# A change to a kernel

A Trainium2 kernel in Tile. Each change is traced through the code before it is run; then its result is given, and at the end why.

## The inputs

From the reference program:

~~~python
D_MODEL = 1024
BATCH = 1
SEQ = 512
DEPTH = 1
N_META = 16
POOL_WIDTH = D_MODEL // 2
POOL_WINDOWS = (2, 4, 8, 16)
POOL_GROUP = POOL_WIDTH // len(POOL_WINDOWS)
N_HEADS = 8
HEAD_DIM = 64
ATTN_WIDTH = N_HEADS * HEAD_DIM
Q_BLOCK = 128
RMS_EPS = 1e-6
IN_SIZES = (POOL_WIDTH, POOL_WIDTH, ATTN_WIDTH, ATTN_WIDTH, ATTN_WIDTH, ATTN_WIDTH, N_HEADS, D_MODEL, D_MODEL)
N_IN = 2 * POOL_WIDTH + 4 * ATTN_WIDTH + N_HEADS + 2 * D_MODEL
CHUNK = 64
TOKEN_BLOCK = 128
EPS = 1e-6
SB_HEADS = 8
SB_HEAD_DIM = 64
SB_WIDTH = SB_HEADS * SB_HEAD_DIM
MLA_HEADS = 8
MLA_NOPE_DIM = 64
MLA_ROPE_DIM = 32
MLA_QK_DIM = MLA_NOPE_DIM + MLA_ROPE_DIM
MLA_V_DIM = 64
MLA_Q_RANK = 384
MLA_KV_RANK = 256
MLA_WIDTH = MLA_HEADS * MLA_V_DIM
ROPE_THETA = 10000.0
MIX_WIDTH = SB_WIDTH + MLA_WIDTH
IN_SPLITS = (SB_WIDTH, 2 * SB_WIDTH, 3 * SB_WIDTH,
             3 * SB_WIDTH + MLA_Q_RANK,
             3 * SB_WIDTH + MLA_Q_RANK + MLA_KV_RANK)
PEER_HEADS = 8
PEER_N_KEYS = 128
def setup_inputs(seed=0):
    out = dict(first_inputs(seed))
    for name, value in second_inputs(seed + 1).items():
        if name != "x":
            out[name + "_2"] = value
    return out
def setup_inputs(seed=0):
    import zlib
    import numpy as np
    out = dict(_drawn_inputs(seed))
    spreads = {}
    factors = {'norm_g': 5.179,
     'attn_norm_2': 2.85,
     'cq_norm_2': 5.763,
     'ckv_norm_2': 3.749,
     'q_norm_2': 5.486,
     'k_norm_2': 6.265,
     'sb_out_norm_2': 5.436,
     'mla_out_norm_2': 5.411,
     'ffn_norm_2': 8.0,
     'peer_w_q_2': 5.318,
     'peer_sub_keys_2': 5.292,
     'peer_u_2': 5.856,
     'peer_v_2': 5.298}
    for name, (base, spread) in spreads.items():
        noise = np.random.default_rng([zlib.crc32(name.encode()), seed]).standard_normal(out[name].shape)
        drawn = base * np.exp(spread * noise) if base else spread * noise
        out[name] = __import__('jax').numpy.asarray(drawn.astype(out[name].dtype))
    for name, factor in factors.items():
        out[name] = (out[name] * factor).astype(out[name].dtype)
    return out
~~~

## The kernel

This version passes the check below. Parts that the changes do not touch are left out, as marked.

~~~python
import math
from contextlib import ExitStack
import numpy as np
import concourse.bass as bass
import concourse.tile as tile
from concourse import mybir
from concourse._compat import with_exitstack
F32 = mybir.dt.float32
F32R = mybir.dt.float32r
BF16 = mybir.dt.bfloat16
I32 = mybir.dt.int32
F16 = mybir.dt.float16
# ... lines 13 to 16 left out
PSUM = bass.MemoryType.PSUM
T = 512
TT = 4
D = 1024
KD = 8
NM = 16
H = 8
# ... lines 24 to 27 left out
INV_FREQ = [float(np.float32(1.0) / np.float32(10000.0 ** (j * 2.0 / 32.0))) for j in range(16)]
# ... lines 29 to 39 left out
def run_all(*gens):
    gens = [g for g in gens if g is not None]
    while gens:
        for g in list(gens):
            try:
                next(g)
            except StopIteration:
                gens.remove(g)
def drain(g):
    for _ in g:
        pass
@with_exitstack
def hybrid_mla_peer_kernel(ctx: ExitStack, tc: tile.TileContext, x, meta, gains, rows, bforget, wf, w1v, w1u, poolw,
                           wup, wout, pos, w2v, w2u, wcq, wckv, wuq, wukv, wo, wpq, skT, uT, peer_u, peer_v, out, stop=None):
    nc = tc.nc
    V, S, G, PE = nc.vector, nc.scalar, nc.gpsimd, nc.tensor
    glob = ctx.enter_context(tc.tile_pool(name="glob", bufs=1))
    scr = ctx.enter_context(tc.tile_pool(name="scr", bufs=1, space=bass.MemoryType.DRAM))
    strm_stack = ctx.enter_context(ExitStack())
    px = ctx.enter_context(tc.tile_pool(name="px", bufs=1, side="right"))
    strm = strm_stack.enter_context(tc.tile_pool(name="strm", bufs=2, side="right"))
    small = ctx.enter_context(tc.tile_pool(name="small", bufs=4))
    ps = ctx.enter_context(tc.tile_pool(name="ps", bufs=1, space=PSUM))
    ctx.enter_context(tc.manual_schedule())
    def bank(tag, bufs):
        return ps.tile([128, 512], F32, name=tag, tag=tag, bufs=bufs)
    def mm_bank():
        return bank("mm", 2)
    ident = glob.tile([128, 128], F32, name="ident")
    gain = glob.tile([128, NGAIN], F32, name="gain")
    mhalf = glob.tile([128, 8], F32, name="mhalf")
    bf_t = glob.tile([8, 1], F32, name="bf_t")
    xres = px.tile([128, TT, D], F32, name="xres", tag="xres")
    pA = ctx.enter_context(tc.tile_pool(name="pA", bufs=1))
    strmB = ctx.enter_context(ExitStack())
    pB = strmB.enter_context(tc.tile_pool(name="pB", bufs=1))
# ... lines 76 to 79 left out
    G.memset(ident, 1.0)
    G.affine_select(ident, ident, pattern=[[1, 128]], compare_op=OP.is_equal, fill=0.0, base=0, channel_multiplier=-1)
    G.memset(mhalf, -0.5)
    identb, mask_c, mask_s, mask_k = [pB.tile([128, 128], BF16, name=n) for n in ("identb", "mask_c", "mask_s", "mask_k")]
    junkb = pB.tile([128, D], BF16, name="junkb")
    stream = []
    for arr, n in ((w1v, 4), (w1u, 16), (wup, 4), (wout, 4), (w2v, 2), (w2u, 4), (wcq, 2), (wckv, 2), (wuq, 2), (wukv, 1),
                   (wo, 4), (wpq, 8)):
        for i in range(n):
            stream.append(arr[i])
# ... lines 90 to 100 left out
    def split_next():
        i = st["split"]
        if i < len(stream):
            r, n = raws.pop(i)
            hi = strm.tile([128, 2048], F32R, name="whi", tag="whi")
            lo = strm.tile([128, 2048], F32R, name="wlo", tag="wlo")
            S.activation(hi[:, :n], r[:, :n], AF.Copy)
# ... lines 108 to 110 left out
    def unit(k, n):
        i = st["use"]
        st["use"] += 1
        while st["split"] <= i:
            split_next()
            load_next()
        hi, lo = splits.pop(i)
        pat = "p (k n) -> p k n"
        return (hi[:, :k * n].rearrange(pat, k=k), lo[:, :k * n].rearrange(pat, k=k))
    def ahead():
        if st["split"] <= st["use"]:
            split_next()
            load_next()
    def mm3(o, L, R, start, stop):
        PE.matmul(o, L[0], R[0], start=start, stop=False)
        PE.matmul(o, L[0], R[1], start=False, stop=False)
        PE.matmul(o, L[1], R[0], start=False, stop=stop)
    def split_evac(hi, lo, src):
        S.activation(hi, src, AF.Copy)
        V.tensor_tensor(lo, src, hi.bitcast(F32), op=OP.subtract)
    def row_of(dst, name, eng=None):
        o, w = ROWS[name]
        (eng or nc.scalar).dma_start(dst, rows[:, o:o + w].to_broadcast([dst.shape[0], w]))
# ... lines 134 to 139 left out
    def col_of(pool, src, n, p=128):
        ss = small.tile([128, 1], F32, name="ss", tag="ss")
        S.activation(junkb[:p, :n], src, AF.Square, accum_out=ss[:p])
        return rstd_from_ss(ss[:p], n, p)
    def sel_of(pair, k, sl):
        return (pair[0][:, k, sl], pair[1][:, k, sl])
    def tok(tt):
        return slice(tt * 128, (tt + 1) * 128)
    def t_tile(u, m, rhs, nk, n=512, o=None):
        o = mm_bank() if o is None else o
        for k in range(nk):
            mm3(o[:, :n], sel_of(u, k, slice(m * 128, (m + 1) * 128)), rhs(k), k == 0, k == nk - 1)
        return o
    def mm_group(o, lhs, u, nk, k0=0, total=None):
        total = nk if total is None else total
        for k in range(nk):
            mm3(o, lhs(k0 + k), (u[0][:, k, :], u[1][:, k, :]), k0 + k == 0, k0 + k == total - 1)
    def tr_tile(src, cols, name="mm", bufs=2):
        b = bank(name, bufs)
        for i, c in enumerate(cols):
            PE.transpose(b[:, tok(i)], src[:, c * 128:(c + 1) * 128], ident)
        return b
    def tail(out_tile, a, b, c, tr, ev, after):
        ahead()
# ... lines 164 to 171 left out
    def weave(main, fill, rate):
        due = 0.0
        for _ in main:
            due += rate
            while due >= 1.0:
                next(fill, None)
                due -= 1.0
        for _ in fill:
            pass
# ... lines 181 to 198 left out
    with ExitStack() as c1:
# ... lines 200 to 287 left out
        V.tensor_tensor(wf2[1], wf_t, wf2[0].bitcast(F32), op=OP.subtract)
# ... lines 289 to 302 left out
        hx = lambda k: (hT[0][:, k, :], hT[1][:, k, :])
# ... lines 304 to 349 left out
        S.activation(fa, fa, AF.Exp, scale=-1.0)
        S.activation(fa, fa, AF.Ln, bias=1.0)
        V.tensor_scalar(fz, fz, -1.0, 0.0, op0=OP.mult, op1=OP.max)
        V.tensor_tensor_scan(C, fz, fa, 0.0, op0=OP.add, op1=OP.add)
# ... lines 354 to 359 left out
        for uu in range(2):
# ... lines 361 to 374 left out
        for uu in range(2):
# ... lines 376 to 384 left out
        def half_tile(u, m, rhs, o, part, nk=8):
            for k in range(part * nk // 2, (part + 1) * nk // 2):
                mm3(o, sel_of(u, k, slice(m * 128, (m + 1) * 128)), rhs(k), k == 0, k == nk - 1)
        def fill1():
# ... lines 389 to 404 left out
            for g in range(4):
# ... lines 406 to 410 left out
                while w < 2 << g:
                    w2 = t1([128, 528], "ws", bufs=2)
# ... lines 413 to 444 left out
        scs, sums = {}, {}
# ... lines 446 to 449 left out
        def meta_scores():
            for par in range(2):
                mi = mm_bank()
                pr = slice(64 * par, 64 * par + 64)
# ... lines 454 to 458 left out
        def att_a(qt, g):
            n = 128 * (qt + 1)
            sc = tB([128, 4, 528], "sc", tag="sc")
            sm = small.tile([128, 4], F32, name="sum1", tag="sum1")
# ... lines 463 to 467 left out
            for hh in range(4):
                h = 4 * g + hh
                pr = slice(64 * (h % 2), 64 * (h % 2) + 64)
# ... lines 471 to 474 left out
                V.tensor_tensor_reduce(sc[:, hh, n0:16 + n], s[:, :w], cb[:, h, n0:16 + n], -1.0,
                                       mnm[:, h:h + 1] if qt == 3 else big, op0=OP.add, op1=OP.min,
                                       accum_out=mn2[:, hh:hh + 1])
                S.activation(sc[:, hh, 0:16 + n], sc[:, hh, 0:16 + n], AF.Exp, scale=-1.0,
                             bias=mn2[:, hh:hh + 1], accum_out=sm[:, hh:hh + 1])
                yield
        def att_b(qt, g):
            n = 128 * (qt + 1)
            sc, sm = scs.pop((qt, g)), sums.pop((qt, g))
# ... lines 484 to 492 left out
            av = bank("av", 1)
            for hh in range(4):
                pt = bank("pt", 2)
                for j in range(qt + 1):
                    PE.transpose(pt[:, tok(j)], sc[:, hh, 16 + j * 128:16 + (j + 1) * 128], ident)
                pts = t1([128, 512], "pts", bufs=2)
# ... lines 499 to 506 left out
            zs = zz[:, qt, g * 256:(g + 1) * 256].rearrange("p (h d) -> p h d", h=4)
# ... lines 508 to 510 left out
        def attention1():
            steps = [(qt, g) for qt in range(4) for g in range(2)]
            prev = None
            for s in steps + [None]:
# ... lines 515 to 517 left out
                while done < 2:
                    done = 0
                    for gg in (ga, gb):
                        try:
                            next(gg)
# ... lines 523 to 526 left out
        weave(attention1(), fill1(), 0.45)
# ... lines 528 to 533 left out
        for uu in range(4):
            u = unit(8, 256)
            for m in range(2):
                o = t_tile(u, m, hx, 8)
                if m == 0:
                    ahead()
                S.activation(ga_t[:, 2 * uu + m, :], o, AF.Tanh, scale=0.5)
            c = uu
            b = bank("s" if c % 2 else "pt", 2)
            for tt in range(TT):
                PE.transpose(b[:, tok(tt)], zz[:, tt, c * 128:(c + 1) * 128], ident)
# ... lines 545 to 551 left out
        for uu in range(4):
            u = unit(8, 256)
            up = (u[0][:, 0:4, :], u[1][:, 0:4, :])
            ua = (u[0][:, 4:8, :], u[1][:, 4:8, :])
            for m in range(2):
                d = 2 * uu + m
                o2 = t_tile(ua, m, yax, 4, o=bank("pt", 2))
                o = t_tile(up, m, ypx, 4, o=bank("s", 2))
                if m == 0:
                    ahead()
                m1 = t1([128, 512], "th", bufs=2)
                m2 = t1([128, 512], "pts", bufs=2)
# ... lines 564 to 566 left out
                S.activation(mg[0][:, d, :], m1, AF.Copy, scale=0.5)
                V.scalar_tensor_tensor(mg[1][:, d, :], m1, 0.5, mg[0][:, d, :].bitcast(F32), op0=OP.mult, op1=OP.subtract)
        for tt in range(TT):
            nc.scalar.dma_start(xres[:, tt, :], x[tok(tt), :])
        h2 = (tA([128, 8, T], "h2_hi", F32R, tag="qk"), tA([128, 8, T], "h2_lo", F32R, tag="vz"))
        xs = tA([128, TT, D], "xs", tag="cb")
        sv = tB([128, 4, T], "sv", tag="ut")
        rr = glob.tile([128, TT, 2], F32, name="rr")
        ssq = {tt: small.tile([128, 2, 2], F32, name="ssq", tag="ssq") for tt in range(TT)}
        def add_half(tt, n, a):
            d = xres[:, tt, n * 512:(n + 1) * 512]
            V.tensor_tensor(d, d, a, op=OP.add)
            S.activation(junkb[:, :512], d, AF.Square, accum_out=ssq[tt][:, n, 0:1])
            V.tensor_tensor(d, d, frow[:, n * 512:(n + 1) * 512], op=OP.mult)
            S.activation(junkb[:, :512], d, AF.Square, accum_out=ssq[tt][:, n, 1:2])
        uv2 = []
        def last1(one, acc):
# ... lines 584 to 592 left out
            def c_(tt):
                for n in range(2):
                    sl = slice(n * 512, (n + 1) * 512)
                    V.scalar_tensor_tensor(xs[:, tt, sl], xres[:, tt, sl], rr[:, tt, 1:2], n2row[:, sl],
                                           op0=OP.mult, op1=OP.mult)
            def tr_(tt):
                names = (("mm", 2), ("mm", 2)) if tt % 2 == 0 else (("av", 1), ("mi", 1))
                bks[tt] = [tr_tile(xs[:, tt, :], range(4 * kk, 4 * kk + 4), *names[kk]) for kk in range(2)]
            def ev_(tt):
                for kk in range(2):
                    sl = (slice(None), slice(4 * kk, 4 * kk + 4), tok(tt))
                    split_evac(h2[0][sl], h2[1][sl], bks[tt][kk].rearrange("p (k t) -> p k t", k=4))
            vacc = []
            def after(tt):
                if tt == 0:
                    uv2.append(unit(4, 512))
                vacc.append(bank("s" if tt % 2 else "pt", 2))
                mm_group(vacc[tt][:, :], lambda k: sel_of(h2, k, tok(tt)), uv2[0], 4, 0, 8)
                if tt == 1:
                    ahead()
                if tt < 3:
                    return
                u = unit(4, 512)
                for t in range(TT):
                    mm_group(vacc[t][:, :], lambda k: sel_of(h2, k, tok(t)), u, 4, 4, 8)
                    if t == 0:
                        ahead()
                    S.copy(sv[:, t, :], vacc[t])
            tail(one, lambda tt: add_half(tt, 1, acc[tt]), b_, c_, tr_, ev_, after)
        for _ in tok_proj(lambda k, sl: sel_of(mg, k, sl), lambda tt, a: add_half(tt, 0, a), last1):
            pass
        for tt in range(TT):
            S.activation(xres[:, tt, :], xres[:, tt, :], AF.Copy, scale=rr[:, tt, 0:1])
    if stop == 1:
        for tt in range(TT):
            nc.sync.dma_start(out[tok(tt), :], xres[:, tt, :])
        return
    with ExitStack() as c2:
        p2 = c2.enter_context(tc.tile_pool(name="p2", bufs=1))
        def t2(shape, name, dt=F32, tag=None, bufs=None):
            return p2.tile(shape, dt, name=name, tag=tag or name, bufs=bufs)
# ... lines 634 to 647 stand in the diff
        row_of(mrow, "qk")
        crow = t2([128, 640], "crow")
        row_of(crow, "ckv")
        posf = t2([128, TT], "posf")
        V.tensor_copy(posf, posi)
# ... lines 653 to 659 stand in the diff
        cs = t2([128, 2, TT, 16], "cs")
        rn = t2([128, TT, 16], "rn")
        C1, C2 = 6.28125, 0.0019350051879882812
        C3 = 2.0 * math.pi - C1 - C2
        MAGIC = 12582912.0
        for w in range(2):
            d = cs[:, w]
            V.tensor_scalar(rn, ang, 1.0 / (2.0 * math.pi), 0.25 if w == 0 else 0.0, op0=OP.mult, op1=OP.add)
            V.tensor_scalar(rn, rn, MAGIC, MAGIC, op0=OP.add, op1=OP.subtract)
            V.scalar_tensor_tensor(d, rn, -C1, ang, op0=OP.mult, op1=OP.add)
            V.scalar_tensor_tensor(d, rn, -C2, d, op0=OP.mult, op1=OP.add)
            V.scalar_tensor_tensor(d, rn, -C3, d, op0=OP.mult, op1=OP.add)
            if w == 0:
                V.tensor_scalar(d, d, math.pi / 2.0, None, op0=OP.add)
            V.tensor_scalar(d, d, 3.1415925, -3.1415925, op0=OP.min, op1=OP.max)
# ... lines 675 to 681 stand in the diff
        ck2 = t2([128, 2, 2, T], "ck2", F32R, tag="ck")
        krot = t2([128, TT, 32], "krot")
        sspe = t2([128, TT], "sspe")
        mqk = {}
        def rope_ops(dst, src, tt, heads):
            c = cs[:, 0, tt, :].unsqueeze(1).to_broadcast([128, heads, 16])
            s = cs[:, 1, tt, :].unsqueeze(1).to_broadcast([128, heads, 16])
            ra = t2([128, 8, 16], "ra", bufs=2)[:, :heads]
            rb = t2([128, 8, 16], "rb", bufs=2)[:, :heads]
            a, b = src[:, :, 0:16], src[:, :, 16:32]
            G.tensor_tensor(ra, a, c, op=OP.mult)
            G.tensor_tensor(rb, b, s, op=OP.mult)
            ra2 = t2([128, 8, 16], "ra", bufs=2)[:, :heads]
            rb2 = t2([128, 8, 16], "rb", bufs=2)[:, :heads]
            G.tensor_tensor(ra2, a, s, op=OP.mult)
            G.tensor_tensor(rb2, b, c, op=OP.mult)
            G.tensor_tensor(dst[:, :, 0:16], ra, rb, op=OP.subtract)
            G.tensor_tensor(dst[:, :, 16:32], ra2, rb2, op=OP.add)
        def prep():
            cn = {}
            lat = lambda tt: (lambda k: sel_of(h2, k, tok(tt)))
            def cq_tile(us, tt):
                o = mm_bank()
                mm_group(o[:, :384], lat(tt), us[0], 4, 0, 8)
                if tt == 3:
                    ahead()
                yield
                mm_group(o[:, :384], lat(tt), us[1], 4, 4, 8)
# ... lines 710 to 715 left out
            def ck_tile(us, tt):
                o = mm_bank()
                mm_group(o[:, :288], lat(tt), us[0], 4, 0, 8)
                if tt == 3:
                    ahead()
                yield
                mm_group(o[:, :288], lat(tt), us[1], 4, 4, 8)
                S.activation(junkb[:, :32], o[:, 256:288], AF.Square, accum_out=sspe[:, tt:tt + 1])
# ... lines 724 to 730 left out
            def c_T(which, dst, tt):
                src = cn.pop((which, tt))
                nk = src.shape[1] // 128
                b = tr_tile(src, range(nk))
                split_evac(dst[:, 0, :, tok(tt)], dst[:, 1, :, tok(tt)], b[:, :nk * 128].rearrange("p (k t) -> p k t", k=nk))
                yield
            def uq_half(us, tt, n):
# ... lines 738 to 740 left out
                o = mm_bank()
                mm_group(o[:, :384], lambda k: (cq2[:, 0, k, tok(tt)], cq2[:, 1, k, tok(tt)]), us[n], 3)
# ... lines 743 to 750 left out
            def q_norm(tt):
                q = cn["qn", tt]
                ss8 = small.tile([128, 8], F32, name="ss8", tag="ss8")
                V.tensor_reduce(ss8, cn.pop(("ss", tt)), axis=AX.X, op=OP.add)
# ... lines 755 to 759 left out
            def uk_half(u, tt, n):
# ... lines 761 to 763 left out
                o = mm_bank()
                for k in range(2):
                    mm3(o, (ck2[:, 0, k, tok(tt)], ck2[:, 1, k, tok(tt)]), sel_of(u, k, slice(n * 512, (n + 1) * 512)),
# ... lines 767 to 772 left out
                V.tensor_copy(mv[:, tt, n * 256:(n + 1) * 256].rearrange("p (h d) -> p h d", h=4), ov[:, :, 64:128])
# ... lines 774 to 776 left out
            def k_norm(tt):
                kn = cn["kn", tt]
                ss8 = small.tile([128, 8], F32, name="ss8", tag="ss8")
                V.tensor_reduce(ss8, cn.pop(("ss", tt))[:, :, 0:64], axis=AX.X, op=OP.add)
# ... lines 781 to 787 left out
            def heads_T(which, tt, hg):
                if which not in mqk:
                    mqk[which] = tA([96, 8, T], "m" + which, tag="qk" if which == "qn" else "vz")
                src, dst = cn[which, tt], mqk[which]
                b = mm_bank()
                for hh in range(4):
                    PE.transpose(b[:96, tok(hh)], src[:, 4 * hg + hh, :], ident)
                bv = b[:96, :].rearrange("p (h t) -> p h t", h=4)
                (S.copy if hg else V.tensor_copy)(dst[:, 4 * hg:4 * hg + 4, tok(tt)], bv)
                yield
            us = [unit(4, 384), unit(4, 384)]
            lo_eng["e"] = G
            for tt in range(TT):
                yield from cq_tile(us, tt)
            us = [unit(4, 288), unit(4, 288)]
            for tt in range(TT):
                yield from c_T("q", cq2, tt)
            for tt in range(TT):
                yield from ck_tile(us, tt)
            us = [unit(3, 384), unit(3, 384)]
            for tt in range(TT):
                yield from c_T("k", ck2, tt)
            yield from uq_half(us, 0, 0)
            yield from uq_half(us, 0, 1)
            for tt in range(1, TT):
                if tt == 3:
                    yield from heads_T("qn", 0, 0)
                    yield from heads_T("qn", 0, 1)
                nq = q_norm(tt - 1)
                next(nq)
                yield from uq_half(us, tt, 0)
                if tt == 3:
                    lo_eng["e"] = V
                    ahead()
                yield from nq
                yield from uq_half(us, tt, 1)
            u = unit(2, 1024)
            nq = q_norm(3)
            next(nq)
            yield from heads_T("qn", 1, 0)
            yield from heads_T("qn", 1, 1)
            yield from nq
            yield from heads_T("qn", 2, 0)
            yield from heads_T("qn", 2, 1)
            yield from uk_half(u, 0, 0)
            yield from uk_half(u, 0, 1)
            nk = k_norm(0)
            next(nk)
            yield from heads_T("qn", 3, 0)
            yield from uk_half(u, 1, 0)
            yield from nk
            yield from heads_T("qn", 3, 1)
            yield from uk_half(u, 1, 1)
            for tt in (1, 2, 3):
                nk = k_norm(tt)
                next(nk)
                yield from heads_T("kn", tt - 1, 0)
                if tt < 3:
                    yield from uk_half(u, tt + 1, 0)
                yield from nk
                yield from heads_T("kn", tt - 1, 1)
                if tt < 3:
                    yield from uk_half(u, tt + 1, 1)
                if tt == 2:
                    ahead()
            yield from heads_T("kn", 3, 0)
            yield from heads_T("kn", 3, 1)
        def z_bank(i):
# ... lines 856 to 902 stand in the diff
                    V.tensor_scalar(ms[i][:, :w], zs[i][:, :w], 0.0, None, op0=OP.max)
                    S.activation(es[i][:, :w], es[i][:, :w], AF.Exp, scale=-1.0)
# ... lines 905 to 936 stand in the diff
        row_of(mix, "mix")
        row_of(frow2, "ffn")
        mxs = (tB([128, 4, T], "mxs_hi", F32R, tag="sc"), tB([128, 4, T], "mxs_lo", F32R, tag="sc"))
        mxm = (tB([128, 4, T], "mxm_hi", F32R, tag="ut"), t2([128, 4, T], "mxm_lo", F32R, tag="cq"))
        todo = []
        keep = {}
        def o_norm(src, key, half, dst, tt):
            def n0():
                keep[key] = col_of(p2, src, T)
            def n1():
                V.scalar_tensor_tensor(src, src, keep.pop(key), mix[:, half * 512:(half + 1) * 512], op0=OP.mult, op1=OP.mult)
            def n2():
                b = tr_tile(src, range(4), "mi", 1)
# ... lines 950 to 992 stand in the diff
                        V.reciprocal(rs, sm[qt])
                        V.tensor_tensor(ml.rearrange("p (h d) -> p h d", h=8), av.rearrange("p (h d) -> p h d", h=8),
                                        rs.unsqueeze(2).to_broadcast([128, 8, 64]), op=OP.mult)
                        todo.extend(o_norm(ml, ("m", qt), 1, mxm, qt))
                yield
        for qt in range(TT):
            todo.extend(o_norm(sso[:, qt, :], ("s", qt), 0, mxs, qt))
        cnt = 0
        for _ in ml_attention():
            cnt += 1
            if todo and cnt % 2 == 0:
                todo.pop(0)()
        while len(todo) > 1:
            todo.pop(0)()
# ... lines 1007 to 1011 left out
        def add_half2(tt, n, a):
            d = xres[:, tt, n * 512:(n + 1) * 512]
            V.tensor_tensor(d, d, a, op=OP.add)
            S.activation(junkb[:, :512], d, AF.Square, accum_out=ssf[tt][:, n:n + 1])
        def last2(one, acc):
# ... lines 1017 to 1021 left out
            def c_(tt):
                for n in range(2):
                    sl = slice(n * 512, (n + 1) * 512)
                    V.scalar_tensor_tensor(xt3[:, tt, sl], xres[:, tt, sl], rsf[tt], frow2[:, sl], op0=OP.mult, op1=OP.mult)
            def tr_(tt):
                names = (("mm", 2), ("mm", 2)) if tt % 2 == 0 else (("av", 1), ("mi", 1))
                bks[tt] = [tr_tile(xt3[:, tt, :], range(4 * kk, 4 * kk + 4), *names[kk]) for kk in range(2)]
            def ev_(tt):
                for kk in range(2):
                    sl = (slice(None), slice(4 * kk, 4 * kk + 4), tok(tt))
                    split_evac(h3[0][sl], h3[1][sl], bks[tt][kk].rearrange("p (k t) -> p k t", k=4))
            def after(tt):
                if tt == 1:
                    st["q0"] = unit(8, 256)
                    qbanks.extend([bank("s", 2), bank("pt", 2)])
                for m in {1: (0,), 2: (1,), 3: (0, 1)}.get(tt, ()):
                    sl = slice(256, 512) if tt == 3 else slice(0, 256)
                    for k in range(KD):
                        mm3(qbanks[m][:, sl], sel_of(st["q0"], k, slice(m * 128, (m + 1) * 128)), sel_of(h3, k, sl),
                            k == 0, k == KD - 1)
            tail(one, lambda tt: add_half2(tt, 1, acc[tt]), b_, c_, tr_, ev_, after)
            lo_eng["e"] = G
            ahead()
        qbanks = []
        mxl = lambda k, sl: sel_of(mxs, k, sl) if k < 4 else sel_of(mxm, k - 4, sl)
        for _ in tok_proj(mxl, lambda tt, a: add_half2(tt, 0, a), last2):
            todo.pop(0)()
    strmB.close()
    if stop == 2:
        for tt in range(TT):
            nc.sync.dma_start(out[tok(tt), :], xres[:, tt, :])
# ... lines 1053 to 1055 left out
    pP = ctx.enter_context(tc.tile_pool(name="pP", bufs=1))
# ... lines 1057 to 1073 left out
    for s in range(128):
        if s + 1 < 128:
            order.append(("v", s + 1))
        if NAHEAD <= s + NX + 1 < 128:
            order.append(("u", s + NX + 1))
# ... lines 1079 to 1081 left out
    def raw_load():
        if so["i"] < len(order):
            kind, j = order[so["i"]]
            r = rfree.pop(0)
            nc.sync.dma_start(r, uT[j] if kind == "u" else vrows[j])
            raw2.append((kind, j, r))
# ... lines 1088 to 1090 left out
    def prep_half(kind, j, n):
        if n == 0:
            k2, j2, r = raw2.pop(0)
# ... lines 1094 to 1099 left out
        src = r[:, n * 512:(n + 1) * 512]
        S.activation(hi, src, AF.Copy)
        (G if kind == "u" or j < NAHEAD - 1 else V).tensor_tensor(lo, src, hi.bitcast(F32), op=OP.subtract)
# ... lines 1103 to 1120 left out
    hx = lambda k: (h3[0][:, k, :], h3[1][:, k, :])
# ... lines 1122 to 1145 left out
    def route(h, banks):
# ... lines 1147 to 1173 left out
        row = tR([128, TT, 16, 2], "row", F16, bufs=1)
        col = tR([128, TT, 16, 2], "col", F16, bufs=1)
# ... lines 1176 to 1179 left out
        for nm, dst, code, table, w in (("a", Ia, row, t0, 18), ("b", Ja, col, t1_, 16)):
            e = tR([128, TT, 16, w], "oh" + nm, F16, bufs=1)
            work.append((nm, dst, code, table, w, e))
        for nm, dst, code, table, w, e in work:
# ... lines 1184 to 1188 left out
        for nm, dst, code, table, w, e in work:
            V.tensor_tensor(e, e, table.unsqueeze(2).to_broadcast([128, TT, 16, w]), op=OP.mult)
        e2s = []
        for nm, dst, code, table, w, e in work:
# ... lines 1193 to 1197 left out
        for (nm, dst, code, table, w, e), e2 in zip(work, e2s):
# ... lines 1199 to 1201 left out
        for (nm, dst, code, table, w, e), e3 in zip(work, e3s):
# ... lines 1203 to 1242 left out
    sm = tR([128, TT, 8], "psm")
    V.tensor_reduce(sm, gg, axis=AX.X, op=OP.add)
    V.reciprocal(sm, sm)
    V.tensor_tensor(gg, gg, sm.unsqueeze(3).to_broadcast([128, TT, 8, 16]), op=OP.mult)
# ... lines 1247 to 1252 left out
        for n, src in enumerate((Ia, Ja, gg)):
# ... lines 1254 to 1307 left out
    gi = {"load": 0, "use": 0}
# ... lines 1309 to 1335 left out
    ob = [bank("s", 2), bank("s", 2), bank("pt", 2), bank("pt", 2), bank("av", 1), bank("mi", 1)]
    def w_stage(j, gl):
        V.tensor_tensor(gl, gl, gslot(j), op=OP.mult)
        hi = tV([128, ND], "w_hi", F32R, bufs=2)
        lo = tV([128, ND], "w_lo", F32R, bufs=2)
        S.activation(hi, gl, AF.Copy)
        V.tensor_tensor(lo, gl, hi.bitcast(F32), op=OP.subtract)
        return hi, lo
    def v_half(j, n, w):
        hv = vw.pop((j, n))
        for tt in range(3):
            mm3(ob[2 * tt + n], (w[0][:, tok(tt)], w[1][:, tok(tt)]), hv, j == 0, j == 127)
# ... lines 1348 to 1351 left out
    for j in range(9 + NR, NAHEAD):
        run_ahead(j)
        while nb < ND // NB and nb * (NAHEAD - 10 - NR) <= (j - 8 - NR) * (ND // NB):
            pend.append(build(0, nb))
            nb += 1
            if len(pend) > 1:
                build_mm(pend.pop(0))
# ... lines 1359 to 1368 left out
    w = w_stage(0, gl.pop(0))
    for s in range(128):
# ... lines 1371 to 1373 left out
        def other(n):
            if gi["use"] < int(gdue):
                gather_step()
            if todo and s >= begin[todo[0][0]]:
                p, b = todo[0]
                if b * span <= (s - begin[p] + 1) * (ND // NB):
                    nxt.append(build(p, b))
                    todo.pop(0)
# ... lines 1382 to 1394 left out
        w2 = w_stage(s + 1, gl.pop(s + 1)) if s + 1 < 128 else None
# ... lines 1396 to 1398 left out
        if gi["use"] < int(gdue):
# ... lines 1400 to 1403 left out
        w = w2
        jobs = nxt
    assert not todo and not jobs
    while gi["use"] < len(items):
# ... lines 1408 to 1415 left out
def _units(w, n):
    k, c = w.shape
    return np.ascontiguousarray(w.reshape(k // 128, 128, c // n, n).transpose(2, 1, 0, 3).reshape(c // n, 128, -1))
def _chunks(w, n, kc):
    k, c = w.shape
    a = w.reshape(k // (128 * kc), kc, 128, c // n, n).transpose(3, 0, 2, 1, 4)
    return np.ascontiguousarray(a.reshape(-1, 128, kc * n))
def _cols(v):
    return np.asarray(v).reshape(-1, 128).T
def lay_out(i):
    i = {k: np.asarray(v) for k, v in i.items()}
    w1 = i["w_in"][0]
    w1v = np.concatenate([w1[:, 2048:2560], w1[:, 2560:3072]], axis=1)
    w1u = np.concatenate([w1[:, 1024:2048], w1[:, 0:1024], w1[:, 3080:5128]], axis=1)
    up, ua = i["w_up_pool"][0], i["w_up_attn"][0]
    w2 = i["w_in_2"][0]
    gains = _cols(i["pool_scale"])
    rows = np.concatenate([i[n].reshape(1, -1) for n in ("norm_g", "final_norm_g", "attn_norm_2", "ffn_norm_2", "cq_norm_2",
                                                         "ckv_norm_2", "q_norm_2", "k_norm_2", "sb_out_norm_2",
                                                         "mla_out_norm_2")], axis=1)
    return {
        "x": i["x"][0],
        "meta": i["meta_tokens"],
        "gains": np.ascontiguousarray(gains),
        "rows": np.ascontiguousarray(rows),
        "bforget": np.ascontiguousarray(i["b_forget"].reshape(8, 1)),
        "wf": np.ascontiguousarray(i["w_in"][0][:, 3072:3080].reshape(8, 128, 8).transpose(1, 0, 2)),
        "w1v": _chunks(w1v, 512, 4),
        "w1u": _units(w1u, 256),
        "poolw": np.ascontiguousarray(i["pool_w"][0].transpose(1, 0, 2)),
        "wup": np.concatenate([_units(up, 256), _units(ua, 256)], axis=2),
# ... lines 1447 to 1453 stand in the diff
        "wukv": _units(i["w_ukv_2"][0], 1024),
        "wo": _chunks(i["w_o_2"][0], 512, 4),
        "wpq": _units(i["peer_w_q_2"][0], 256),
        "skT": np.ascontiguousarray(i["peer_sub_keys_2"][0].transpose(3, 1, 0, 2).reshape(128, 16, 128)),
        "uT": np.ascontiguousarray(i["peer_u_2"][0].reshape(128, 128, 8, 128).transpose(1, 3, 2, 0).reshape(128, 128, 1024)),
        "peer_u": i["peer_u_2"][0],
        "peer_v": i["peer_v_2"][0],
    }
def kernel(**inputs):
    import concourse.bacc as _bacc
    from concourse.bass_utils import run_bass_kernel_spmd as _run
    nc = _bacc.Bacc("TRN2", target_bir_lowering=False, num_devices=1)
    arrays, args = {}, []
    for name, a in lay_out(inputs).items():
        a = np.ascontiguousarray(a)
        arrays[f"in_{name}"] = a
        args.append(nc.dram_tensor(f"in_{name}", a.shape, mybir.dt.from_np(a.dtype), kind="ExternalInput").ap())
    args.append(nc.dram_tensor("out_0", (T, D), F32, kind="ExternalOutput").ap())
# ... lines 1472 to 1475 left out
~~~

## The check

Each version is built for the chip and then run in the instruction-level simulator with its race detector on. The run must end, and the outputs must be finite and agree with the reference within bounds. A version can fail by a data race, a semaphore race, a deadlock, NaN or inf, wrong values, a read of memory that it has not written, or a refusal by the build. The simulator fills memory that was never written with NaN and refuses most reads of bytes that still belong to an earlier tile. Tile gives a tile its slot at its first write; tiles of one tag take their slots in the order in which the code first writes them, while other ready work may be reordered; a deadlock over slots is found when the kernel is built.

## Change 1, to the kernel above

~~~diff
--- before.py
+++ after.py
@@ -634,14 +634,14 @@
         hx = lambda k: (h2[0][:, k, :], h2[1][:, k, :])
         sq = tB([128, 4, T], "sq", tag="sc")
         sk = tB([128, 4, T], "sk", tag="sc")
-        def sqk(dst, scl):
-            for uu in range(2):
-                u = unit(8, 256)
-                for m in range(2):
-                    o = t_tile(u, m, hx, 8)
-                    if m == 0:
-                        ahead()
-                    S.activation(dst[:, 2 * uu + m, :], o, AF.Copy, scale=scl)
+        def sqk_half(dst, scl, us, m, part, live):
+            if part == 0:
+                live["o"] = mm_bank()
+            o = live["o"]
+            for k in range(4 * part, 4 * part + 4):
+                mm3(o, sel_of(us, k, slice((m % 2) * 128, (m % 2 + 1) * 128)), hx(k), k == 0, k == KD - 1)
+            if part == 1:
+                S.activation(dst[:, m, :], o, AF.Copy, scale=scl)
         posi = t2([128, TT], "posi", I32)
         nc.scalar.dma_start(posi, pos)
         mrow = t2([128, 192], "mrow")
@@ -653,7 +653,10 @@
         invf = t2([128, 16], "invf")
         for j in range(16):
             G.memset(invf[:, j:j + 1], INV_FREQ[j])
-        sqk(sq, 0.125)
+        usq, usk = unit(8, 256), unit(8, 256)
+        live = {}
+        for part in range(2):
+            sqk_half(sq, 0.125, usq, 0, part, live)
         ang = t2([128, TT, 16], "ang")
         V.tensor_tensor(ang, posf.unsqueeze(2).to_broadcast([128, TT, 16]),
                         invf.unsqueeze(1).to_broadcast([128, TT, 16]), op=OP.mult)
@@ -675,7 +678,29 @@
             S.activation(d, d, AF.Sin)
         V.tensor_scalar(mrow[:, 0:96], mrow[:, 0:96], 96.0 ** -0.5, None, op0=OP.mult)
         S.preload_act_table_set("natural_log_exp_and_others")
-        sqk(sk, 1.0)
+        for part in range(2):
+            sqk_half(sk, 1.0, usk, 0, part, live)
+        ready = {0}
+        def heads_qk():
+            uq_, uk_ = usq, usk
+            for m in range(1, 4):
+                if m == 2:
+                    uq_ = unit(8, 256)
+                for part in range(2):
+                    sqk_half(sq, 0.125, uq_, m, part, live)
+                    if part == 1 and m == 1:
+                        ahead()
+                    yield
+                if m == 2:
+                    uk_ = unit(8, 256)
+                for part in range(2):
+                    sqk_half(sk, 1.0, uk_, m, part, live)
+                    if part == 1:
+                        ready.add(m)
+                        if m == 1:
+                            ahead()
+                    yield
+            ahead()
         so_ = tA([128, 2, TT, T], "so", tag="cb")
         sso, mv = so_[:, 0], so_[:, 1]
         cq2 = t2([128, 2, 3, T], "cq2", F32R, tag="cq")
@@ -856,47 +881,47 @@
             return bank("mi", 1) if i % 3 == 2 else bank("s", 2)
         def z_bank4(i):
             return (mm_bank if i % 2 else lambda: bank("s", 2))()
-        def a_T(i, f, qt, heads, pts):
-            n = 128 * (qt + 1)
+        def segs(step):
+            c, r_ = 0, []
+            for h, qt in step:
+                n = 128 * (qt + 1)
+                r_.append((h, qt, c, n))
+                c += n
+            return r_, c
+        def a_T(i, f, step, pts):
+            sg, w = segs(step)
             pt = bank("pt", 2)
-            for gi in range(len(heads)):
-                for j in range(qt + 1):
-                    c = gi * n + j * 128
-                    PE.transpose(pt[:, c:c + 128], f[:, c:c + 128], ident)
-            w = len(heads) * n
+            for c in range(0, w, 128):
+                PE.transpose(pt[:, c:c + 128], f[:, c:c + 128], ident)
             pts[i] = t2([128, 512], "pts", bufs=2)
             (S.copy if i % 2 else V.tensor_copy)(pts[i][:, :w], pt[:, :w])
-        def a_V(i, qt, heads, pts, src, avs):
-            n = 128 * (qt + 1)
-            if qt not in avs:
-                avs[qt] = bank("av", 1)
-            for gi, h in enumerate(heads):
+        def a_V(i, step, pts, src, av, col):
+            for h, qt, c, n in segs(step)[0]:
                 for j in range(qt + 1):
-                    c = gi * n + j * 128
-                    PE.matmul(avs[qt][:, h * 64:(h + 1) * 64], pts[i][:, c:c + 128], src[:, j, h * 64:(h + 1) * 64],
-                              start=(j == 0), stop=(j == qt))
+                    PE.matmul(av[:, col(h, qt):col(h, qt) + 64], pts[i][:, c + j * 128:c + (j + 1) * 128],
+                              src[:, j, h * 64:(h + 1) * 64], start=(j == 0), stop=(j == qt))
             pts.pop(i)
-        def sb_attention():
-            steps = [(0, (0, 2, 4, 6)), (0, (1, 3, 5, 7)), (1, (0, 2)), (1, (4, 6)), (1, (1, 3)), (1, (5, 7))]
-            steps += [(qt, (h,)) for qt in (2, 3) for h in range(H)]
+        def sb_attention(fill):
+            steps = []
+            for m in range(4):
+                a, b = 2 * m, 2 * m + 1
+                steps += [((a, 0), (a, 2)), ((b, 0), (b, 2)), ((a, 1), (b, 1)), ((a, 3),), ((b, 3),)]
             n_ = len(steps)
             zs, es, ms, fs, pts, avs = {}, {}, {}, {}, {}, {}
             def scores(i):
-                qt, heads = steps[i]
-                n = 128 * (qt + 1)
+                while i // 5 not in ready:
+                    next(fill)
                 z = zs[i] = z_bank(i)
-                for gi, h in enumerate(heads):
+                for h, qt, c, n in segs(steps[i])[0]:
                     pr = slice(64 * (h % 2), 64 * (h % 2) + 64)
-                    PE.matmul(z[:, gi * n:(gi + 1) * n], sq[pr, h // 2, tok(qt)], sk[pr, h // 2, 0:n], start=True, stop=False)
-                    PE.matmul(z[:, (gi + 1) * n - 128:(gi + 1) * n], identb, mask_s, start=False, stop=True)
-            def left(i):
-                return len(steps[i][1]) * 128 * (steps[i][0] + 1)
+                    PE.matmul(z[:, c:c + n], sq[pr, h // 2, tok(qt)], sk[pr, h // 2, 0:n], start=True, stop=False)
+                    PE.matmul(z[:, c + n - 128:c + n], identb, mask_s, start=False, stop=True)
             scores(0)
             for i in range(n_ + 3):
                 if i + 1 < n_:
                     scores(i + 1)
                 if i < n_:
-                    w = left(i)
+                    w = segs(steps[i])[1]
                     es[i] = t2([128, 512], "sbe", bufs=2)
                     ms[i] = t2([128, 512], "sbm", bufs=2)
                     S.activation(es[i][:, :w], zs[i][:, :w], AF.Abs)
@@ -905,32 +930,35 @@
                 yield
                 if 0 <= i - 1 < n_:
                     p = i - 1
-                    qt, heads = steps[p]
-                    n, w = 128 * (qt + 1), left(p)
+                    sg, w = segs(steps[p])
                     f = fs[p] = t2([128, 512], "sbf", bufs=3)
-                    for gi in range(len(heads)):
-                        rv_ = slice((gi + 1) * n - 1, gi * n - 1 if gi else None, -1)
+                    for h, qt, c, n in sg:
+                        rv_ = slice(c + n - 1, c - 1 if c else None, -1)
                         V.tensor_tensor_scan(f[:, rv_], ms[p][:, rv_], es[p][:, rv_], 0.0, op0=OP.add, op1=OP.add)
                     V.tensor_tensor(f[:, :w], zs[p][:, :w], f[:, :w], op=OP.subtract)
                     zs.pop(p), es.pop(p), ms.pop(p)
                 if i < n_:
-                    S.activation(es[i][:, :w_of(i)], es[i][:, :w_of(i)], AF.Ln, bias=1.0)
+                    w = segs(steps[i])[1]
+                    S.activation(es[i][:, :w], es[i][:, :w], AF.Ln, bias=1.0)
                 if 0 <= i - 2 < n_:
-                    a_T(i - 2, fs.pop(i - 2), *steps[i - 2], pts)
+                    a_T(i - 2, fs.pop(i - 2), steps[i - 2], pts)
                 yield
                 if 0 <= i - 1 < n_:
-                    w = left(i - 1)
+                    w = segs(steps[i - 1])[1]
                     S.activation(fs[i - 1][:, :w], fs[i - 1][:, :w], AF.Exp)
                 if 0 <= i - 3 < n_:
-                    qt, heads = steps[i - 3]
-                    a_V(i - 3, qt, heads, pts, sv, avs)
-                    if i - 3 == n_ - 1 or steps[i - 2][0] != qt:
-                        V.tensor_copy(sso[:, qt, :], avs.pop(qt))
-                yield
-        def w_of(i):
-            qt = 0 if i < 2 else 1 if i < 6 else 2 if i < 14 else 3
-            return 384 if qt == 2 else 512
-        weave(sb_attention(), prep(), 1)
+                    m = (i - 3) // 5
+                    if m not in avs:
+                        avs[m] = bank("av", 1)
+                    a_V(i - 3, steps[i - 3], pts, sv, avs[m], lambda h, qt: qt * 128 + (h % 2) * 64)
+                    if (i - 3) % 5 == 4:
+                        V.tensor_copy(sso[:, :, m * 128:(m + 1) * 128], avs.pop(m).rearrange("p (t d) -> p t d", t=4))
+                yield
+        def fill2():
+            yield from heads_qk()
+            yield from prep()
+        fill = fill2()
+        weave(sb_attention(fill), fill, 1.1)
         mqT, mkT = mqk["qn"], mqk["kn"]
         rows2 = t2([128, 2, D], "rows2", tag="ck")
         mix, frow2 = rows2[:, 0, :], rows2[:, 1, :]
@@ -950,43 +978,47 @@
                 split_evac(dst[0][:, :, tok(tt)], dst[1][:, :, tok(tt)], b.rearrange("p (k t) -> p k t", k=4))
             return [n0, n1, n2]
         def ml_attention():
-            steps = [(0, (0, 1, 2, 3)), (0, (4, 5, 6, 7)), (1, (0, 1)), (1, (2, 3)), (1, (4, 5)), (1, (6, 7))]
-            steps += [(qt, (h,)) for qt in (2, 3) for h in range(H)]
+            steps = []
+            for g in range(2):
+                steps.append(tuple((h, 0) for h in range(4 * g, 4 * g + 4)))
+            for g in range(4):
+                steps.append(((2 * g, 1), (2 * g + 1, 1)))
+            steps += [((h, qt),) for qt in (2, 3) for h in range(H)]
             n_ = len(steps)
             zs, fs, pts, avs, sm = {}, {}, {}, {}, {}
             def scores(i):
-                qt, heads = steps[i]
-                n = 128 * (qt + 1)
                 z = zs[i] = z_bank4(i)
-                for gi, h in enumerate(heads):
-                    PE.matmul(z[:, gi * n:(gi + 1) * n], mqT[:, h, tok(qt)], mkT[:, h, 0:n], start=True, stop=False)
-                    PE.matmul(z[:, (gi + 1) * n - 128:(gi + 1) * n], identb, mask_k, start=False, stop=True)
+                for h, qt, c, n in segs(steps[i])[0]:
+                    PE.matmul(z[:, c:c + n], mqT[:, h, tok(qt)], mkT[:, h, 0:n], start=True, stop=False)
+                    PE.matmul(z[:, c + n - 128:c + n], identb, mask_k, start=False, stop=True)
             for i in range(3):
                 scores(i)
             for i in range(n_ + 2):
                 if i + 3 < n_:
                     scores(i + 3)
                 if i < n_:
-                    qt, heads = steps[i]
-                    n, w, nh = 128 * (qt + 1), w_of(i), len(heads)
+                    sg, w = segs(steps[i])
+                    nh, qt = len(sg), sg[0][1]
                     if qt not in sm:
                         sm[qt] = small.tile([128, 8], F32, name="sm8", tag="sm8")
                     nm = small.tile([128, 4], F32, name="nm", tag="nm")
                     V.tensor_reduce(nm[:, :nh], zs[i][:, :w].rearrange("p (h n) -> p h n", h=nh), axis=AX.X, op=OP.max,
                                     negate=True)
                     f = fs[i] = t2([128, 512], "sbf", bufs=3)
-                    for gi, h in enumerate(heads):
-                        S.activation(f[:, gi * n:(gi + 1) * n], zs[i][:, gi * n:(gi + 1) * n], AF.Exp,
-                                     bias=nm[:, gi:gi + 1], accum_out=sm[qt][:, h:h + 1])
+                    for gi, (h, qt, c, n) in enumerate(sg):
+                        S.activation(f[:, c:c + n], zs[i][:, c:c + n], AF.Exp, bias=nm[:, gi:gi + 1],
+                                     accum_out=sm[qt][:, h:h + 1])
                     zs.pop(i)
                 yield
                 if 0 <= i - 1 < n_:
-                    a_T(i - 1, fs.pop(i - 1), *steps[i - 1], pts)
+                    a_T(i - 1, fs.pop(i - 1), steps[i - 1], pts)
                 yield
                 if 0 <= i - 2 < n_:
-                    qt, heads = steps[i - 2]
-                    a_V(i - 2, qt, heads, pts, mv, avs)
-                    if i - 2 == n_ - 1 or steps[i - 1][0] != qt:
+                    qt = steps[i - 2][0][1]
+                    if qt not in avs:
+                        avs[qt] = bank("av", 1)
+                    a_V(i - 2, steps[i - 2], pts, mv, avs[qt], lambda h, qt: h * 64)
+                    if i - 2 == n_ - 1 or steps[i - 1][0][1] != qt:
                         av = avs.pop(qt)
                         rs = small.tile([128, 8], F32, name="rs8", tag="rs8")
                         ml = t2([128, 512], "mlo", tag="sbe", bufs=2)
@@ -1447,7 +1479,7 @@
         "wout": _chunks(i["w_out"][0], 512, 4),
         "pos": np.ascontiguousarray(i["positions_2"].reshape(4, 128).T),
         "w2v": _chunks(w2[:, 1024:1536], 512, 4),
-        "w2u": _units(w2[:, 0:1024], 256),
+        "w2u": _units(np.concatenate([w2[:, 0:256], w2[:, 512:768], w2[:, 256:512], w2[:, 768:1024]], axis=1), 256),
         "wcq": _chunks(w2[:, 1536:1920], 384, 4),
         "wckv": _chunks(w2[:, 1920:2208], 288, 4),
         "wuq": _units(i["w_uq_2"][0], 384),
~~~

### Trace

1. Hunks in diff order.
- Hunk 1: `sqk` becomes `sqk_half`; one `mm` bank held in `live["o"]` over two parts; writes `dst[:, m, :]` of `sq`/`sk` (tag `sc`).
- Hunk 2: two `unit(8, 256)` calls back to back (tags `whi`, `wlo`, `strm` bufs=2); `sq` chunk 0.
- Hunk 3: `sk` chunk 0; generator `heads_qk` for m=1..3, the set `ready`, three `ahead()` sites.
- Hunk 4: `segs`, `a_T`, `a_V`, new `sb_attention` steps; `scores` pulls `fill`; banks `s`, `mi`, `pt`, `av`.
- Hunk 5: reversed scan by segment, `av` per head pair, strided copy into `sso` (tag `cb`), weave rate 1.1.
- Hunk 6: `ml_attention` rewritten on `segs`.
- Hunk 7: `w2u` column order.

2. Layout. Units of `w2u` become U0 = `w2[:, 0:256]` (q chunks 0,1), U1 = `w2[:, 512:768]` (k chunks 0,1), U2 = q chunks 2,3, U3 = k chunks 2,3. The calls take `usq`=U0, `usk`=U1, then at m=2 `uq_`=U2 and `uk_`=U3. The slice `(m % 2) * 128` gives 0, 128, 0, 128 for m=0..3. The mapping matches.

3. Slots of `whi`/`wlo`: does a split wait on a reader written after it? Before hunk 2, `after` ends with `ahead()` at t==0 of the second `w2v` unit, so U0 is split. `unit` for `usk` runs `split_next` for U1, which needs the slot of the second `w2v` unit, whose matmuls are all issued earlier.
- `ahead()` after sq m=1 part 1: use = U2, split = U2, so U2 is split into U0's slot. U0's last reader is that same part, already issued.
- `ahead()` after sk m=1 part 1: use = U2, split = U3; `st["split"] <= st["use"]` is false, nothing happens.
- `uq_ = unit` pops U2. `uk_ = unit` splits U3 into U1's slot; U1's last reader was sk m=1.
- Final `ahead()`: use = split = wcq0, split into U2's slot, last read by sq m=3.
- `prep`: `us = [unit(4, 384), unit(4, 384)]` pops wcq0 and splits wcq1 into U3's slot, last read by sk m=3, issued earlier.
At most two pairs are live, and each release depends on earlier code only.

4. `live["o"]` across a yield. Between part 0 and part 1 the main generator runs. `z_bank` prints `bank("mi", 1) if i % 3 == 2 else bank("s", 2)`, so `sb_attention` takes no `mm` tile. Other groups go to other banks, so no `start=True` clears this bank's bits. Part 1 continues with k=4..7, start false, stop at k==7.

5. `ready` and `next(fill)`. `fill` is advanced from `weave` only while main is suspended at a yield, and from `scores` only while `fill` is suspended, so it is never re-entered. `heads_qk` has 12 yields; `ready.add(m)` precedes yields 4, 8 and 12. `scores(5)` is called at i=4 after 12 main yields, about 13 fill steps, so all of m=1..3 is ready. `StopIteration` cannot reach the loop. Reads `sq[pr, h // 2, ...]` with h//2 = i//5 follow their writers in code order. Writes of later chunks interleave with reads of chunk 0 on other bytes of the same tile, under Tile's tracking.

6. Segments for m=0 (a=0, b=1):
- step 0: (0,0) c=0 n=128; (0,2) c=128 n=384; w=512.
- step 1: the same for head 1.
- step 2: (0,1) c=0 n=256; (1,1) c=256 n=256; w=512.
- steps 3, 4: n=512.
Twenty steps, every w = 512, every column of `z` written. Scan slice for c=128, n=384 is `slice(511, 127, -1)`; for c=0, n=128 it is `slice(127, None, -1)`. Both cover the segment. `a_T` transposes four blocks.

7. Bits in `z`. Each segment is a `start=True` matmul then its mask matmul; the next segment's start clears bits only after the earlier segment has finished. The values hold on an in-order engine.

8. Row tiles in `z`. The old steps, such as `(0, (0, 2, 4, 6))`, `(0, (1, 3, 5, 7))`, `(1, (0, 2))`, `(1, (1, 3))`, had one head parity per `z` tile. `pr = slice(64 * (h % 2), 64 * (h % 2) + 64)` sets the operand partitions, and a 64-row operand's start partition is its row tile. New steps 0, 1, 3, 4 keep one parity. Step 2, `((a, 1), (b, 1))`, mixes them. For i=2, bank `mi`, TensorE issues:
- A: `z[:, 0:256]`, `sq[0:64, 0, tok(1)]`, rows 0-63.
- B: `z[:, 128:256]`, `identb`, all 128 rows.
- C: `z[:, 256:512]`, `sq[64:128, 0, tok(1)]`, rows 64-127.
- D: mask, 128 rows.
A and C write all four quadrants of one bank from different row tiles. The Trainium skill, "PSUM — Partial Sum Buffer", states that different row tiles must not access one bank at the same time, that software must synchronize them, and that this raises the collision error.

9. Does B close it? The Trainium skill, "TensorE: Matmul & The Clock Gate", states that matmuls start and end in program order, but also that matmuls in different row groups run concurrently. Start and end order does not make A finish before C starts. B shares rows with both A and C, which may serialize them in the array, but the Trainium skill does not say that a full-array matmul between two row tiles separates their writes. No semaphore sits between A and C: Tile gives two TensorE instructions on one tile queue order only, and A to D are one tile. C has no data dependency on A or B. The same pattern recurs at steps 7, 12 and 17. No printed line closes it.

10. `av` per m. `col = qt * 128 + (h % 2) * 64`: step 0 writes 0:64 and 256:320, step 1 64:128 and 320:384, step 2 128:192 and 192:256, step 3 384:448, step 4 448:512. All 512 columns are written. Each group runs j=0..qt contiguously with K=128, so a later start clears only finished groups. The copy at `(i - 3) % 5 == 4` maps block t to `sso[:, t, m*128:(m+1)*128]`, heads 2m and 2m+1 in order. The next `bank("av", 1)` is taken one trip later, after that copy. The last copy is at i=22, inside `range(23)`.

11. `sso` shares tile `so_` with `mv`, written in `uk_half`; tag `cb` was last held by `xs`, whose transposes are earlier. `o_norm` reads `sso[:, qt, :]` after `weave` drains. `mqk["qn"]` takes tag `qk` after the last `h2` readers, and `heads_qk` precedes `prep` in `fill2`.

12. `ml_attention`. Steps give (qt 0, four heads, n=128), (qt 1, two heads, n=256), then w=384 and w=512, as `w_of` returned. The loop variable `qt` is overwritten with the same value. `mqT[:, h, ...]` always starts at partition 0, one row tile. `w_of` and `left` have no printed user left; the `w` read by the `ms`/`es` lines is set just above.

13. Weighing. Slots, bits, indices and first writes close in steps 2 to 7 and 10 to 12. The one open place is step 2 of `sb_attention`: row tiles 0-63 and 64-127 write one bank with only queue order and one mask matmul between them, where the earlier version kept parities in separate `z` tiles. It is first met at `scores(2)`. If the intervening 128-row matmul counts as separation, the version passes. The forecast is a PSUM bank conflict reported as a race.

Verdict before the run: it fails with a data race (chance of passing: 42 in 100).

### Result

The version failed with a data race.

~~~text
PsumBankConflict: PSUM bank conflict (core 0): PE WRITE(mi_3230) and the earlier PE WRITE(mi_3230) both use PSUM bank 6, partitions 0-31, and nothing orders them: the earlier instruction is PE instruction #2047 and engine PE is only synchronized with PE instructions through #1998. PSUM collision: two Tensor Engine matmuls from different row tiles (stationary operands at SBUF partitions 0 and 64, tiling mode 64x128) write the same PSUM bank quadrant (partitions 0-127 and 0-127) without ordering. The PE array runs different row tiles of one tiling mode concurrently; on trn2 this is NRT error 1004 (PSUM_COLLISION) at 4 or more fp32 columns per matmul and silently wrong sums at 1-2 columns.
Prior Instruction I-3231 :  PE Matmult out=[dt.float32@mi_3230_set:[[512, 128], [1, 256]]] in=[dt.float32@sk_3059_set:[[2048, 64], [1, 256]], dt.float32@sq_3058_set+128:[[2048, 64], [1, 128]]] start_tensor_calc=True stop_tensor_calc=False tile_size=(64, 128) tile_position=(0, 0) 
Current Instruction I-3233 :  PE Matmult out=[dt.float32@mi_3230_set+256:[[512, 128], [1, 256]]] in=[dt.float32@sk_3059_set+131072:[[2048, 64], [1, 256]], dt.float32@sq_3058_set+131200:[[2048, 64], [1, 128]]] start_tensor_calc=True stop_tensor_calc=False tile_size=(64, 128) tile_position=(64, 0) 
~~~

## Trying a fix

Step 8 found it. `mi_3230` is the bank of `scores(2)`: I-3231 is its matmul A at `tile_position=(0, 0)`, I-3233 its C at `(64, 0)`, both over partitions 0-127. The repair gives `(a, 1)` and `(b, 1)` separate banks, at every `m`.

~~~diff
--- before.py
+++ after.py
@@ -906,9 +906,9 @@
             for m in range(4):
                 a, b = 2 * m, 2 * m + 1
-                steps += [((a, 0), (a, 2)), ((b, 0), (b, 2)), ((a, 1), (b, 1)), ((a, 3),), ((b, 3),)]
+                steps += [((a, 0), (a, 2)), ((b, 0), (b, 2)), ((a, 1),), ((b, 1),), ((a, 3),), ((b, 3),)]
             n_ = len(steps)
             zs, es, ms, fs, pts, avs = {}, {}, {}, {}, {}, {}
             def scores(i):
-                while i // 5 not in ready:
+                while i // 6 not in ready:
                     next(fill)
                 z = zs[i] = z_bank(i)
@@ -948,9 +948,9 @@
                     S.activation(fs[i - 1][:, :w], fs[i - 1][:, :w], AF.Exp)
                 if 0 <= i - 3 < n_:
-                    m = (i - 3) // 5
+                    m = (i - 3) // 6
                     if m not in avs:
                         avs[m] = bank("av", 1)
                     a_V(i - 3, steps[i - 3], pts, sv, avs[m], lambda h, qt: qt * 128 + (h % 2) * 64)
-                    if (i - 3) % 5 == 4:
+                    if (i - 3) % 6 == 5:
                         V.tensor_copy(sso[:, :, m * 128:(m + 1) * 128], avs.pop(m).rearrange("p (t d) -> p t d", t=4))
                 yield
~~~

Every `z` tile now holds one head parity, so its 64-row matmuls share a row tile. Six steps per pair make 24, and `ready`, `avs` and the copy count by six; the last copy falls at i=26 of `range(27)`. Two steps are 256 wide, which `segs` handles. Bank rotation by `i % 3` is unchanged. The longer weave shifts the interleaving with `prep`, where a hidden slot or left-out-line fault could still show, but that is less likely. Chance of passing: 86 in 100.

The patched version passed the check.

The run confirms that one head parity per `z` tile passes the check; the patched version was not run on a chip. It cures the fault and adds no explicit wait. It gives up the step shared by `(a, 1)` and `(b, 1)`: 24 steps instead of 20. The forecast's "Two steps are 256 wide" holds for each head pair; over all four pairs it is eight. The other hunks were not tested alone.

## Why change 1 failed

The rule comes from the message and from the Trainium skill, "PSUM — Partial Sum Buffer": different row tiles of one tiling mode must not write one bank and quadrant unsynchronized. Before the change the same `pr` slices were safe because each score tile held heads of one parity, as in `(1, (0, 2))`.

Whether this harms on a chip is open, not run: queue order and one 128-row mask matmul are all that stand between the two writes.

The trace in hindsight. Step 8 decided it and holds. The run of change 1 settles the doubt of steps 9 and 13 for the check: the mask matmul between A and C does not count as ordering. The patched version passed with the parities apart, which bears the step out. Step 3 rested on the left-out end of `split_next` and the left-out `load_next`, step 11 on the left-out tag-helper lines. The trace named no second fault, and the passing run showed none.

To carry over. When a change regroups matmuls of fewer than 128 rows into shared PSUM tiles, list the operand start partition and the output quadrants of every matmul writing each tile. Different row tiles of one tiling mode that write the same bank and quadrant within one tile, with no wait, explicit drain or other engine's access to that bank between them, have only queue order between them, and an intervening full-height matmul did not satisfy the check.
